# Second-half mixer schedule and FFN-up buffers: paired-column SGU projection, gpsimd queue for the q/k turn, pre-normalised FFN input in the last layer, new placement of the activation tiles

A Trainium2 kernel in Tile, reviewed for correctness before it was run.

## The reference

~~~python
import jax, jax.numpy as jnp
from jax import lax
import numpy as np
D_MODEL = 1024
BATCH = 1
SEQ = 512
DEPTH = 2
RW_HEADS = 8
RW_HEAD_DIM = 64
RW_WIDTH = RW_HEADS * RW_HEAD_DIM
RW_DECAY_RANK = 64
RW_ICLR_RANK = 64
RW_GATE_RANK = 128
RW_COLS = 3 * RW_WIDTH + RW_DECAY_RANK + RW_ICLR_RANK + RW_GATE_RANK
RW_GN_EPS = 64e-5
RET_HEADS = 4
RET_QK_DIM = 64
RET_V_DIM = 128
RET_QK_WIDTH = RET_HEADS * RET_QK_DIM
RET_V_WIDTH = RET_HEADS * RET_V_DIM
RET_COLS = 2 * RET_QK_WIDTH + 2 * RET_V_WIDTH
RET_CHUNK = 128
ROPE_BASE = 10000.0
SG_GROUPS = 4
SG_CHUNK = 128
SG_WIDTH = 512
SG_GROUP_DIM = SG_WIDTH // SG_GROUPS
SG_COLS = 2 * SG_WIDTH
N_BRANCH = 3
BRANCH_WIDTH = 512
GATE_COLS = N_BRANCH * D_MODEL
IN_COLS = RW_COLS + RET_COLS + SG_COLS + GATE_COLS
D_FF = 2816
CONV_WIDTH = 3
EPS = 1e-6
kernel_name = "hybrid_rwkv7_retention_sgu_gated_merge"
def rmsnorm(x, g):
    xf = x.astype(jnp.float32)
    y = xf * lax.rsqrt(jnp.mean(xf * xf, axis=-1, keepdims=True) + EPS) * g.astype(jnp.float32)
    return y.astype(x.dtype)
def rwkv7_scan(r, w, k, v, kk, a):
    B, S, H, N = r.shape
    def step(state, inp):
        r_t, w_t, k_t, v_t, kk_t, a_t = inp
        sa = jnp.einsum('bhvk,bhk->bhv', state, -kk_t)
        state = (state * w_t[:, :, None, :]
                 + sa[..., None] * (kk_t * a_t)[:, :, None, :]
                 + v_t[..., None] * k_t[:, :, None, :])
        y = jnp.einsum('bhvk,bhk->bhv', state, r_t)
        return state, y
    xs = tuple(jnp.moveaxis(t.astype(jnp.float32), 1, 0) for t in (r, w, k, v, kk, a))
    s0 = jnp.zeros((B, H, N, N), jnp.float32)
    _, ys = lax.scan(step, s0, xs)
    return jnp.moveaxis(ys, 0, 1)
def rwkv7_branch(p, mu, w0, w_up, a0, a_up, g_up, k_k, k_a, r_k, lnx_g, lnx_b):
    B, S, _ = p.shape
    p_prev = jnp.pad(p, ((0, 0), (1, 0), (0, 0)))[:, :S]
    p = p + mu * (p_prev - p)
    cuts = [RW_WIDTH, 2 * RW_WIDTH, 3 * RW_WIDTH, 3 * RW_WIDTH + RW_DECAY_RANK,
            3 * RW_WIDTH + RW_DECAY_RANK + RW_ICLR_RANK]
    r, k, v, wd, ad, gd = jnp.split(p, cuts, axis=-1)
    w = -jax.nn.softplus(-(w0 + jnp.tanh(wd) @ w_up)) - 0.5
    decay = jnp.exp(-jnp.exp(w.astype(jnp.float32)))
    a = jax.nn.sigmoid(a0 + ad @ a_up)
    g = jax.nn.sigmoid(gd) @ g_up
    kk = (k * k_k).astype(jnp.float32)
    k = k * (1.0 + (a - 1.0) * k_a)
    def heads(t):
        return t.reshape(B, S, RW_HEADS, RW_HEAD_DIM)
    r, k, v, decay, a, kk = map(heads, (r, k, v, decay, a, kk))
    kk = kk / jnp.maximum(jnp.sqrt(jnp.sum(kk * kk, axis=-1, keepdims=True)), 1e-12)
    y = rwkv7_scan(r, decay, k, v, kk, a)
    mean = jnp.mean(y, axis=-1, keepdims=True)
    var = jnp.mean(jnp.square(y - mean), axis=-1, keepdims=True)
    y = (y - mean) * lax.rsqrt(var + RW_GN_EPS) * lnx_g + lnx_b
    y = y + jnp.sum(r * k * r_k, axis=-1, keepdims=True) * v
    return (y.reshape(B, S, RW_WIDTH) * g).astype(p.dtype)
def rotary(t, cos, sin):
    t1, t2 = jnp.split(t, 2, axis=-1)
    c = cos[None, :, None, :]
    s = sin[None, :, None, :]
    return jnp.concatenate([t1 * c - t2 * s, t2 * c + t1 * s], axis=-1)
def retention_branch(p, cos, sin):
    B, S, _ = p.shape
    nC = S // RET_CHUNK
    q, k, v, g = jnp.split(p, [RET_QK_WIDTH, 2 * RET_QK_WIDTH, 2 * RET_QK_WIDTH + RET_V_WIDTH], axis=-1)
    q = rotary(q.reshape(B, S, RET_HEADS, RET_QK_DIM), cos, sin)
    k = rotary(k.reshape(B, S, RET_HEADS, RET_QK_DIM), cos, sin) * (RET_QK_DIM ** -0.5)
    v = v.reshape(B, S, RET_HEADS, RET_V_DIM)
    def chunks(t):
        return t.reshape(B, nC, RET_CHUNK, RET_HEADS, t.shape[-1]).transpose(0, 3, 1, 2, 4)
    qc, kc, vc = chunks(q), chunks(k), chunks(v)
    log_gamma = jnp.log(1.0 - 2.0 ** (-5.0 - jnp.arange(RET_HEADS, dtype=jnp.float32)))
    pos = jnp.arange(RET_CHUNK, dtype=jnp.float32)
    diff = pos[:, None] - pos[None, :]
    decay_in = jnp.where(diff[None] >= 0,
                         jnp.exp(jnp.maximum(diff, 0.0)[None] * log_gamma[:, None, None]), 0.0)
    scores = jnp.einsum('bhnid,bhnjd->bhnij', qc, kc) * decay_in[:, None]
    inner = jnp.einsum('bhnij,bhnje->bhnie', scores, vc)
    k_dec = jnp.exp((RET_CHUNK - 1.0 - pos)[None] * log_gamma[:, None])
    kv = jnp.einsum('bhnjd,bhnje,hj->nbhde', kc, vc, k_dec).astype(jnp.float32)
    chunk_decay = jnp.exp(RET_CHUNK * log_gamma)[None, :, None, None]
    def step(R, kv_n):
        return R * chunk_decay + kv_n, R
    _, R_prev = lax.scan(step, jnp.zeros((B, RET_HEADS, RET_QK_DIM, RET_V_DIM), jnp.float32), kv)
    q_dec = jnp.exp((pos + 1.0)[None] * log_gamma[:, None])
    cross = jnp.einsum('bhnid,nbhde,hi->bhnie', qc, R_prev, q_dec)
    y = (inner + cross).transpose(0, 2, 3, 1, 4).reshape(B, S, RET_HEADS, RET_V_DIM)
    y = y * lax.rsqrt(jnp.mean(y * y, axis=-1, keepdims=True) + EPS)
    return (y.reshape(B, S, RET_V_WIDTH) * jax.nn.silu(g)).astype(p.dtype)
def sgu_branch(p, ln_g, ln_b, w_s, b_s):
    B, S, _ = p.shape
    nC = S // SG_CHUNK
    z = jax.nn.gelu(p, approximate=False)
    u, v = jnp.split(z, 2, axis=-1)
    vf = v.astype(jnp.float32)
    mean = jnp.mean(vf, axis=-1, keepdims=True)
    var = jnp.mean(jnp.square(vf - mean), axis=-1, keepdims=True)
    v = ((vf - mean) * lax.rsqrt(var + EPS) * ln_g + ln_b).astype(p.dtype)
    vc = v.reshape(B, nC, SG_CHUNK, SG_GROUPS, SG_GROUP_DIM)
    causal = jnp.tril(jnp.ones((SG_CHUNK, SG_CHUNK), dtype=bool))
    w = jnp.where(causal[None], w_s, 0.0)
    mixed = jnp.einsum('gij,bnjgd->bnigd', w, vc) + b_s.T[:, :, None]
    return u * mixed.reshape(B, S, SG_WIDTH)
def conv_ffn(h, w_up, conv_w, conv_b, w_down):
    S = h.shape[1]
    u = h @ w_up
    up = jnp.pad(u, ((0, 0), (CONV_WIDTH - 1, 0), (0, 0)))
    c = conv_b
    for j in range(CONV_WIDTH):
        c = c + conv_w[j] * up[:, j:j + S]
    gate, val = jnp.split(c, 2, axis=-1)
    return (jax.nn.silu(gate) * val) @ w_down
def _normal(k, shape, scale):
    return scale * jax.random.normal(k, shape, jnp.float32)
def setup_inputs(seed: int = 0) -> dict:
    key = jax.random.key(seed)
    ks = jax.random.split(key, 32)
    L = DEPTH
    f32 = jnp.float32
    return {
        "x": jax.random.normal(ks[0], (BATCH, SEQ, D_MODEL), f32),
        "norm1_g": 1.0 + _normal(ks[1], (L, D_MODEL), 0.05),
        "w_in": _normal(ks[2], (L, D_MODEL, IN_COLS), D_MODEL ** -0.5),
        "rw_mu": jax.random.uniform(ks[3], (L, RW_COLS), f32),
        "rw_w0": jax.random.uniform(ks[4], (L, RW_WIDTH), f32, -6.0, 1.0),
        "rw_w_up": _normal(ks[5], (L, RW_DECAY_RANK, RW_WIDTH), 0.1 * RW_DECAY_RANK ** -0.5),
        "rw_a0": _normal(ks[6], (L, RW_WIDTH), 0.1),
        "rw_a_up": _normal(ks[7], (L, RW_ICLR_RANK, RW_WIDTH), 0.3 * RW_ICLR_RANK ** -0.5),
        "rw_g_up": _normal(ks[8], (L, RW_GATE_RANK, RW_WIDTH), RW_GATE_RANK ** -0.5),
        "rw_k_k": 0.85 + _normal(ks[9], (L, RW_WIDTH), 0.05),
        "rw_k_a": 1.0 + _normal(ks[10], (L, RW_WIDTH), 0.05),
        "rw_r_k": _normal(ks[11], (L, RW_HEADS, RW_HEAD_DIM), 0.1),
        "rw_lnx_g": 1.0 + _normal(ks[12], (L, RW_HEADS, RW_HEAD_DIM), 0.05),
        "rw_lnx_b": _normal(ks[13], (L, RW_HEADS, RW_HEAD_DIM), 0.02),
        "sg_ln_g": 1.0 + _normal(ks[14], (L, SG_WIDTH), 0.05),
        "sg_ln_b": _normal(ks[15], (L, SG_WIDTH), 0.02),
        "sg_w_s": _normal(ks[16], (L, SG_GROUPS, SG_CHUNK, SG_CHUNK), SG_CHUNK ** -0.5),
        "sg_b": 1.0 + _normal(ks[17], (L, SG_GROUPS, SG_CHUNK), 0.1),
        "w_branch": _normal(ks[18], (L, N_BRANCH, BRANCH_WIDTH, D_MODEL), BRANCH_WIDTH ** -0.5),
        "w_out": _normal(ks[19], (L, D_MODEL, D_MODEL), 0.5 * D_MODEL ** -0.5),
        "norm2_g": 1.0 + _normal(ks[20], (L, D_MODEL), 0.05),
        "ffn_w_up": _normal(ks[21], (L, D_MODEL, 2 * D_FF), D_MODEL ** -0.5),
        "ffn_conv_w": _normal(ks[22], (L, CONV_WIDTH, 2 * D_FF), CONV_WIDTH ** -0.5),
        "ffn_conv_b": _normal(ks[23], (L, 2 * D_FF), 0.02),
        "ffn_w_down": _normal(ks[24], (L, D_FF, D_MODEL), 0.5 * D_FF ** -0.5),
        "final_g": 1.0 + _normal(ks[25], (D_MODEL,), 0.05),
    }
def reference(x, norm1_g, w_in, rw_mu, rw_w0, rw_w_up, rw_a0, rw_a_up, rw_g_up, rw_k_k, rw_k_a,
              rw_r_k, rw_lnx_g, rw_lnx_b, sg_ln_g, sg_ln_b, sg_w_s, sg_b, w_branch, w_out,
              norm2_g, ffn_w_up, ffn_conv_w, ffn_conv_b, ffn_w_down, final_g):
    B, S, _ = x.shape
    inv_freq = 1.0 / (ROPE_BASE ** jnp.linspace(0.0, 1.0, RET_QK_DIM // 2, dtype=jnp.float32))
    ang = jnp.arange(S, dtype=jnp.float32)[:, None] * inv_freq[None, :]
    cos, sin = jnp.cos(ang), jnp.sin(ang)
    in_cuts = [RW_COLS, RW_COLS + RET_COLS, RW_COLS + RET_COLS + SG_COLS]
    for l in range(DEPTH):
        h = rmsnorm(x, norm1_g[l])
        p = h @ w_in[l]
        p_rw, p_ret, p_sg, gate_logits = jnp.split(p, in_cuts, axis=-1)
        y_rw = rwkv7_branch(p_rw, rw_mu[l], rw_w0[l], rw_w_up[l], rw_a0[l], rw_a_up[l], rw_g_up[l],
                            rw_k_k[l], rw_k_a[l], rw_r_k[l], rw_lnx_g[l], rw_lnx_b[l])
        y_ret = retention_branch(p_ret, cos, sin)
        y_sg = sgu_branch(p_sg, sg_ln_g[l], sg_ln_b[l], sg_w_s[l], sg_b[l])
        branches = jnp.stack([y_rw, y_ret, y_sg], axis=2)
        proj = jnp.einsum('bsgc,gcd->bsgd', branches, w_branch[l])
        gates = jax.nn.sigmoid(gate_logits.reshape(B, S, N_BRANCH, D_MODEL))
        x = x + jnp.sum(gates * proj, axis=2) @ w_out[l]
        x = x + conv_ffn(rmsnorm(x, norm2_g[l]), ffn_w_up[l], ffn_conv_w[l], ffn_conv_b[l], ffn_w_down[l])
    return rmsnorm(x, final_g)
_drawn_inputs = setup_inputs
def setup_inputs(seed=0):
    import zlib
    import numpy as np
    out = dict(_drawn_inputs(seed))
    spreads = {}
    factors = {'rw_w_up': 8.0,
     'rw_a0': 6.153,
     'rw_k_k': 6.454,
     'rw_k_a': 5.313,
     'rw_lnx_g': 5.555,
     'rw_lnx_b': 8.0,
     'sg_ln_g': 6.454,
     'sg_ln_b': 24.82,
     'ffn_conv_b': 4.939,
     'sg_b': 3.161,
     'norm2_g': 2.828}
    for name, (base, spread) in spreads.items():
        noise = np.random.default_rng([zlib.crc32(name.encode()), seed]).standard_normal(out[name].shape)
        drawn = base * np.exp(spread * noise) if base else spread * noise
        out[name] = __import__('jax').numpy.asarray(drawn.astype(out[name].dtype))
    for name, factor in factors.items():
        out[name] = (out[name] * factor).astype(out[name].dtype)
    return out
~~~

## The kernel before

This version passed the check below.

Parts that the change does not touch are left out, as marked.

~~~python
import math
from contextlib import ExitStack, nullcontext, suppress
import numpy as np
import concourse.bass as bass
from concourse import mybir
F32 = mybir.dt.float32
F32R = mybir.dt.float32r
AF = mybir.ActivationFunctionType
ALU = mybir.AluOpType
AX = mybir.AxisListType
ADD, SUB, MUL, POW, MAX = ALU.add, ALU.subtract, ALU.mult, ALU.pow, ALU.max
L = 2
D = 1024
S = 512
NC = 4
NFF = 22
DFF = 2816
RWC, RETC, SGC = 1792, 1536, 1024
NU, NR, NFP = 31, 16, 39
FIRST = (12, 4, 0, 8)
FILL = (36, 2, 1)
KEPT = 6
SEQ = "0 H 0 S 0 U S U S 0 S 0 0 S 2 2 Y 0 0 2 1 2 1 2 1 2 1 2 1 2 1 1 1"
NRAW = 3
RING = 4096
AHEAD = {None: 2, "p": 4, "r": 3, "f": 3, "u": 5, "q": 4}
DEEP = 6
EXP_HALF = math.exp(-0.5)
PC = {}
# ... lines 30 to 34 left out
NPC = _o
CC = {}
# ... lines 37 to 40 left out
NCC = _o
class Emit:
    def __init__(self, ctx, tc, a, plan=None):
# ... lines 44 to 47 left out
        tp = lambda n, b, **k: ctx.enter_context(tc.tile_pool(name=n, bufs=b, **k))
# ... lines 49 to 61 left out
    def u(self, shape=(128, 512), dt=F32, n="u"):
        return self.up.tile(list(shape), dt, name=self.nm(n), tag="u")
    def acc(self, shape=(128, 512)):
        return self.pa.tile(list(shape), F32, name=self.nm("acc"), tag="acc")
    def sm(self, shape=(128, 512)):
        return self.ps.tile(list(shape), F32, name=self.nm("sm"), tag="sm")
    def small(self, shape, n="s", bufs=None):
        kw = {} if bufs is None else {"bufs": bufs}
        return self.sp.tile(list(shape), F32, name=self.nm(n), tag=n, **kw)
    def rw(self, shape, n, bufs):
        return self.rwp.tile(list(shape), F32, name=self.nm(n), tag=n, bufs=bufs)
    def r(self, shape=(128, 512), dt=F32, n="r"):
        return self.rg.tile(list(shape), dt, name=self.nm(n), tag="r")
    def unit(self, name, l, i, c0, n=512):
        at = len(self.used)
        self.used.append((name, l, i, c0, n, self.pool))
        if self.plan is None:
            self.load(self.used[at])
            self.part(self.used[at])
            return self.parts.pop()
        assert self.plan[at] == self.used[at]
        done = 0
        while self.npart < len(self.plan):
            u = self.plan[self.npart]
            if u[5] == "p" and done > 1 and self.npart > at:
                break
            done += 1
            if self.npart > at and (self.npart - at > AHEAD[u[5]] or u[5] == "f" and self.fp is None):
                break
            while self.nraw < len(self.plan) and self.nraw < self.npart + (DEEP if self.plan[self.nraw][5] == "q" else NRAW):
                self.load(self.plan[self.nraw])
            self.part(u)
# ... lines 94 to 97 left out
    def load(self, u):
        name, l, i, c0, n, _ = u
        raw = self.u(n="wr") if u[5] == "q" and self.nraw % 2 else self.wp.tile([128, 512], F32, name=self.nm("wr"), tag="wr", bufs=NRAW)
        src = self.tsum[(l, *i)] if name == "tsum" else self.a[name][l, i]
        with self.tc.high_priority():
            self.kept(self.nc.sync.dma_start(raw[:, :n], src[:, c0:c0 + n]))
        self.raws.append(raw)
        self.nraw += 1
    def part(self, u):
        raw, n, pool = self.raws.pop(0), u[4], u[5]
        self.turn = (self.turn + 1) % 5 if pool in ("p", "q") else 4
        if pool is None or self.turn < 3:
            hi, lo = [self.wp.tile([128, 512], F32R, name=self.nm(t), tag=t, bufs=3) for t in ("wh", "wl")]
        else:
            hi, lo = [{"f": self.f, "r": self.r, "u": self.u, "p": self.u, "q": self.u}[pool](dt=F32R, n=t) for t in ("sh", "sl")]
        with self.tc.high_priority() if pool in (None, "p", "q") else nullcontext():
            self.kept(self.nc.scalar.copy(hi[:, :n], raw[:, :n]))
            self.kept(self.nc.vector.tensor_tensor(lo[:, :n], raw[:, :n], hi[:, :n], op=SUB))
        self.parts.append((hi, lo))
        self.npart += 1
    def split(self, src, al=None):
        al = al or self.u
        hi, lo = al(dt=F32R, n="hi"), al(dt=F32R, n="lo")
        self.nc.scalar.copy(hi, src)
        self.nc.vector.tensor_tensor(lo, src, hi, op=SUB)
        return hi, lo
    def mm3(self, ps, w, x, start, stop, **kw):
        (wh, wl), (xh, xl) = w, x
        def mm(*x, **y):
            i = self.nc.tensor.matmul(*x, **y, **kw)
            if self.pin:
                self.tc.keep_in_program_order(i)
        mm(ps, wh, xl, start=start, stop=False)
        mm(ps, wh, xh, start=False, stop=False)
        mm(ps, wl, xh, start=False, stop=stop)
    def matF(self, ps, w, xs):
        for _ in self.matFg(ps, w, xs):
            pass
    def matFg(self, ps, w, xs):
        K = len(xs)
        for k0 in range(0, K, 4):
            nk = min(4, K - k0)
            hi, lo = self.unit(*w[:3], w[3] + k0 * 128, nk * 128)
            for j in range(nk):
                k = k0 + j
                sl = slice(j * 128, j * 128 + 128)
                self.mm3(ps, (hi[:, sl], lo[:, sl]), xs[k], k == 0, k == K - 1)
            yield
    def colF(self, l, idx):
        ps = self.acc()
        self.matF(ps, ("wall", l, idx, 0), self.h)
        return ps
    def supK(self, l, idx):
        pss = [self.acc() for _ in range(NC)]
        for k in range(8):
            w = self.unit("wall", l, idx + k // 2, k % 2 * 512)
            xh, xl = self.h[k]
            for c in range(NC):
                cs = slice(c * 128, c * 128 + 128)
                self.mm3(pss[c], (xh[:, cs], xl[:, cs]), w, k == 0, k == 7)
            if k < 7:
                yield
        return pss
    def supT(self, l, idx):
        w = [self.unit("wall", l, idx + k // 2, k % 2 * 512) for k in range(8)]
        for c in range(NC):
            ps = self.acc()
            for k in range(8):
                (wh, wl), (xh, xl) = w[k], self.h[k]
                xh, xl = xh[:, c * 128:c * 128 + 128], xl[:, c * 128:c * 128 + 128]
                self.mm3(ps, (xh, xl), (wh, wl), k == 0, k == 7)
            yield c, ps
    def norm_z(self, st, xj, gname):
        g = self.p(gname, len(st["z"]))
        hi, lo = self.u(dt=F32R, n="hi"), self.u(dt=F32R, n="lo")
        self.kept(self.nc.scalar.activation(hi, xj, AF.Copy, scale=g))
        self.kept(self.nc.vector.scalar_tensor_tensor(lo, xj, g, hi, op0=MUL, op1=SUB))
        st["z"].append((hi, lo))
    def norm_sq(self, st, xj):
        sq = self.u(n="sq")
        self.kept(self.nc.scalar.activation(sq, xj, AF.Square))
        if st["acc"] is not None:
            self.kept(self.nc.vector.tensor_tensor(sq, st["acc"], sq, op=ADD))
        st["acc"] = sq
    def turned(self, o, T, t, q):
        self.nc.vector.transpose(T.rearrange("p (f j d) -> p j f d", j=4, d=32), t.rearrange("p (j f d) -> p j f d", j=4, d=32))
        d = self.trip(T, q)
        for f in range(4):
            q.dma_start(o[32 * f:32 * f + 32, :].rearrange("d (a x) -> d a x", a=4), d[:, f * 128:f * 128 + 128].rearrange("(a d) x -> d a x", d=32))
    def trip(self, t, q):
        d = self.dp.tile([128, 512], F32, name=self.nm("tr"))
        q.dma_start(d, t)
        return d
    def sums(self, l):
        P, V, po = self.nc.gpsimd, self.nc.vector, self.tc.keep_in_program_order
        for q in range(NFF // 2):
            b = [self.pp.tile([128, 512], F32, name=self.nm("pre"), tag="pre") for _ in range(4)]
            for i, t in enumerate(b):
                po(P.dma_start(t, self.a["wdt"][l - 1, 2 * q + i // 2][:, i % 2 * 512:i % 2 * 512 + 512]))
            yield
            for p, o, x, op in ((7, 3, 1, SUB), (5, 1, 0, SUB), (6, 0, 3, ADD), (4, 2, 0, SUB)):
                po(V.tensor_tensor(b[o], b[o], b[x], op=op))
                self.tsum[l, q, p] = self.dp.tile([128, 512], F32, name=self.nm("ts"))
                po(P.dma_start(self.tsum[l, q, p], b[o]))
                if p == 5:
                    yield
            yield
    def presum(self, l, ok=True):
        if ok and l == L - 1:
            next(self.sum, None)
    def norm_new(self):
        return {"z": [], "acc": None}
    def norm_stats(self, st):
        nc = self.nc
        pt = self.sm((128, 4))
        for c in range(NC):
            self.tc.keep_in_program_order(nc.tensor.matmul(pt[:, c:c + 1], st["acc"][:, c * 128:c * 128 + 128], self.c("ones")[:, 0:1], start=True, stop=True))
        ms = self.small((128, 4), "ms")
        nc.vector.tensor_scalar(ms, pt, 1.0 / D, 1e-6, op0=MUL, op1=ADD)
        self.rsT = self.small((128, 4), "rs")
        nc.gpsimd.tensor_tensor(self.rsT, ms, self.c("mhalf")[:, 0:4], op=POW)
    def norm_rows(self):
        pb = self.sm()
        for c in range(NC):
            self.tc.keep_in_program_order(self.nc.tensor.transpose(pb[:, c * 128:c * 128 + 128], self.rsT[:, c:c + 1].to_broadcast([128, 128]), self.c("ident")))
        self.rsF = self.small((128, 512), "rsF", bufs=1)
        self.nc.scalar.copy(self.rsF, pb)
    def norm_bcast(self, st, cols):
        nc, po = self.nc, self.tc.keep_in_program_order
# ... lines 227 to 231 left out
        nc.scalar.activation(rms, pb, AF.Sqrt, scale=1.0 / D, bias=self.c("eps"))
        self.rsF = self.small((128, 512), "rsF", bufs=1)
        for c in range(NC):
            cs = slice(c * 128, c * 128 + 128)
            nc.vector.reciprocal(self.rsF[:, cs], rms[:, cs])
        if cols:
            t = self.u((128, 4, 4, 32), n="rst")
            nc.vector.transpose(t.rearrange("p c b r -> p (c b r)"), self.rsF)
            self.rsT = self.small((128, 4), "rs")
            for b in range(4):
                nc.gpsimd.tensor_copy(self.rsT[32 * b:32 * b + 32, :], t[32 * b:32 * b + 32, :, b, 0])
    def firstK(self, st):
        self.h, self.pin = st["z"], True
        pss = [self.acc() for _ in FIRST]
        for k in range(8):
            if k == 6:
                self.norm_stats(st)
            elif k == 7:
                self.norm_rows()
            hi, lo = self.unit("wk0", 0, k, 0)
            for i, ps in enumerate(pss):
                s = slice(i * 128, i * 128 + 128)
                self.mm3(ps, (hi[:, s], lo[:, s]), self.h[k], k == 0, k == 7)
        self.pin = False
        return pss
    def firstF(self, l, ids, st, at):
        self.h = st["z"]
        pss = [self.acc() for _ in ids]
        gs = [self.matFg(ps, ("wall", l, i, 0), self.h) for ps, i in zip(pss, ids)]
        self.pin = True
        for i, g in enumerate(gs + gs):
            if i == at:
                self.norm_bcast(st, l and ids[0] == 12)
            next(g)
        self.pin = False
        return pss
    def c(self, n):
        i = list(CC).index(n)
        end = list(CC.values())[i + 1] if i + 1 < len(CC) else NCC
        return self.con[:, CC[n]:end]
    def p(self, n, j):
        return self.pc[:, PC[n] + j:PC[n] + j + 1]
    def run(self):
        nc, tc, a, V = self.nc, self.tc, self.a, self.nc.vector
        self.con = self.cp.tile([128, NCC], F32, name="con")
        self.tsum = {}
        self.rst = self.cp.tile([128, 512], F32, name="rst")
        self.bonesR = self.cp.tile([128, 128], F32R, name="bonesR")
        self.ones = self.cp.tile([128, 128], F32R, name="ones")
        V.memset(self.rst, 1.0)
        wu = self.acc()
        for i in range(5):
            nc.tensor.matmul(wu[:, 0:256], self.rst[:, 0:128], self.rst[:, 256:512], start=True, stop=True)
        self.pc = self.sp.tile([128, 64], F32, name="g1", tag="g1", bufs=1)
# ... lines 286 to 288 left out
        with tc.high_priority():
            tc.keep_in_program_order(nc.scalar.dma_start(self.pc[:, 0:8], a["pcols"][0][:, PC["n1"]:PC["n1"] + 8]))
            for j in range(8):
                tc.keep_in_program_order((nc.scalar if j in (1, 3) else nc.sync).dma_start(xs[j], a["xT"][:, j, :]))
                if self.plan and j in (0, 1, 2):
                    self.load(self.plan[self.nraw])
        tc.keep_in_program_order(nc.scalar.copy(self.small((128, 1), "ms"), self.rst[:, 0:1]))
        tc.keep_in_program_order(nc.scalar.copy(self.ones, self.rst[:, 0:128]))
        for step in "z0 w z1 w z2 w z3 s0 s1 w z4 s2 z5 s3 w c z6 s4 w z7 s5 s6 s7 w w".split():
            if step == "w":
                if self.plan:
                    if self.nraw == self.npart:
                        self.load(self.plan[self.nraw])
                    self.part(self.plan[self.npart])
            elif step == "c":
                g1 = self.pc
                self.load_pc(0)
                tc.keep_in_program_order(nc.scalar.dma_start(self.con, a["con"]))
                self.pc, g1 = g1, self.pc
            elif step[0] == "z":
                self.norm_z(st, xs[int(step[1])], "n1")
            else:
                self.norm_sq(st, xs[int(step[1])])
        self.keep, self.pc = False, g1
        xd = [a["xT"][:, j, :] for j in range(8)]
        for l in range(L):
            mg = self.mixer(l, st)
            st = self.norm_new()
            x = self.wout(l, mg, xd, st)
            st["sq"] = self.split(st["acc"])
            act = self.ffn_up(l, st, x if l == L - 1 else None)
            if l == L - 1:
                self.last(act)
            else:
                st = self.norm_new()
                x, xd = self.ffn_down(l, act, x, st)
                st["sq"] = self.split(st["acc"])
            self.rp.__exit__(None, None, None)
            self.fp = None
    def load_pc(self, l):
        self.pc = self.sp.tile([128, NPC], F32, name=self.nm("pc"), tag="pc")
        self.tc.keep_in_program_order(self.nc.scalar.dma_start(self.pc, self.a["pcols"][l]))
    def mixer(self, l, nst):
        self.pool = None
        with self.tc.tile_pool(name=f"rw{l}", bufs=1) as rp:
            self.rwp = rp
            self.filler = self.fillers(l)
            st = self.rwkv(l, nst)
        for _ in self.filler:
            pass
        self.rp = self.tc.tile_pool(name=f"ff{l}", bufs=NFP)
        self.fp = self.rp.__enter__()
        self.gup, self.bs, self.ws = self.f(n="gup"), self.f((128, 4, 128), n="bs"), self.f((128, 4, 128), n="ws")
        with self.tc.high_priority():
            self.nc.sync.dma_start(self.gup, self.a["gup"][l])
        self.nc.sync.dma_start(self.bs.rearrange("p g i -> p (g i)"), self.a["sgb"][l:l + 1, :].to_broadcast([128, 512]))
        self.nc.sync.dma_start(self.ws, self.a["sgw"][l])
        self.pool = "f"
        sg, out = self.sgu_v(l), self.rwkv_out(l, *st)
        self.nc.vector.tensor_tensor(self.ws, self.ws, self.c("le").unsqueeze(1).to_broadcast([128, 4, 128]), op=MUL)
        self.qk = []
        for c in range(NC):
            self.qk.append(self.f(n="qkT"))
            self.turned(self.qk[c], self.f(n="qkt"), self.ro[c], self.nc.sync)
        self.wsp = self.split(self.ws.rearrange("p g i -> p (g i)"), self.f)
        for step in (sg, sg, out, sg, None, out, sg, out, out):
            next(step) if step else self.sgu_bias()
        yrw, ysg, mg, out, m2 = self.yrw, [], [], [], 0
        self.pool = "r"
        rest = self.sgu_u(l, range(2, 4))
        rows = iter([(None, 0, (0, 1)), (0, 1), (1, 2, (2,)), (2, 3, (3,)), (3, None)])
        for step in SEQ.split():
            if step == "S":
                ysg += self.ret_row(*next(rows))
            elif step == "H":
                self.ret_heads()
            elif step == "U":
                next(rest), next(rest)
            elif step == "Y":
                yret = self.ret_out()
            elif step == "0":
                mg.append(self.merge(l, 0, len(mg), yrw))
            elif step == "2":
                mg[m2] = self.merge(l, 2, m2, ysg, mg[m2])
                m2 += 1
            else:
                out.append(self.split(self.merge(l, 1, len(out), yret, mg[len(out)], self.nc.vector), self.f))
        return out
    def fillers(self, l):
        yield from self.gates(l)
        yield from self.ret_proj(l)
        self.ug = []
        yield from self.sgu_u(l, range(2))
    def gates(self, l):
        self.gd = {}
        for br in range(3):
            for m in range(8):
                pg = self.acc()
                g = self.matFg(pg, ("wall", l, 34 + br * 8 + m, 0), self.h)
                next(g)
                yield
                next(g)
                t = self.u(n="gth")
                self.nc.vector.tensor_tensor(t, pg, self.rsF, op=MUL)
                self.nc.scalar.activation(t, t, AF.Tanh, scale=0.5)
                d = self.dp.tile([128, 512], F32, name=self.nm("gd"))
                self.nc.scalar.dma_start(d, t)
                self.gd[br, m] = d
                yield
    def fill(self, n, pin=False):
        self.pin = pin
# ... lines 400 to 402 left out
    def f(self, shape=(128, 512), dt=F32, n="a"):
        return self.fp.tile(list(shape), dt, name=self.nm(n), tag="a")
    def rwkv(self, l, nst):
        nc, V, A, a = self.nc, self.nc.vector, self.nc.scalar, self.a
        T, P = nc.tensor, nc.gpsimd
        q8 = lambda t: t.rearrange("p (c t) -> p c t", t=64)
# ... lines 409 to 419 left out
        po(V.tensor_scalar(nkk, pcol("kk", 4), -0.5, None, op0=MUL))
        n2, pr, sw = self.small((128, 4, 8), "n2"), self.small((128, 4, 16), "pr"), self.small((128, 4, 8), "sw")
        Ws = []
        for i in range(2):
            wua, s = self.u(n="wua"), self.u(dt=F32R, n="wus")
            self.tc.keep_in_program_order(nc.scalar.dma_start(wua, a["wua"][l, i]))
            A.copy(s, wua)
            Ws.append((wua, s))
        ready = dict(zip(FIRST, self.firstF(l, FIRST[:3], nst, 3) if l else self.firstK(nst)))
        for i, (wua, s) in enumerate(Ws):
            self.tc.keep_in_program_order(P.tensor_tensor(s[64:128, :], wua[64:128, :], s[64:128, :], op=SUB))
            Ws[i] = s
        def col(m):
            ps = ready.pop(m) if m in ready else self.colF(l, m)
            p = self.r(n="rwp")
            V.tensor_tensor(p, ps, self.rsF, op=MUL)
            t = self.r(n="rwc")
            A.activation(t, p, AF.Identity, scale=omu[:, m:m + 1])
# ... lines 438 to 453 left out
        GB = self.rwp.tile([128, 32, 128], F32, name=self.nm("GB"))
        F = self.rwp.tile([128, 4, 8], F32, name=self.nm("F"))
        xb, U, St = [self.rwp.tile([128, 4, 64], F32, name=self.nm(n)) for n in ("XB", "U", "S")]
# ... lines 457 to 588 left out
        Q = self.sm((128, 2, 4, 64))
        for m, h in mh:
            mm(Q[hv[h], 1, m, :], Y[m][hv[1 - h], 0, 0:64], vop(hv[1 - h], m, 0), m == 0)
        for c in range(8):
# ... lines 593 to 607 left out
            Q = self.sm((128, 2, 4, 64)) if c < 7 else None
# ... lines 609 to 671 left out
    def solve(self, G, n2, then):
        V, A, T = self.nc.vector, self.nc.scalar, self.nc.tensor
# ... lines 674 to 684 left out
        GD = self.rw((128, 32, 32), "cs", 3)
# ... lines 686 to 688 left out
        NS = self.rw((128, 32, 32), "cs", 3)
        TS = self.rw((128, 32, 32), "cs", 3)
        TMP = self.rwp.tile([128, 288], F32, name=self.nm("TMP"))
# ... lines 692 to 704 left out
        TD = self.rw((128, 32, 32), "cs", 3)
        for e in (slice(0, 16), slice(16, 32)):
            V.transpose(TD[:, :, e].rearrange("p u s -> p s u"), TS[:, :, e].rearrange("p t s -> p s t"))
        TT = self.rw((128, 32, 32), "cs", 3)
# ... lines 709 to 776 left out
    def rotate(self, l, qs, tabs):
        nc, V, a, po = self.nc, self.nc.vector, self.a, self.tc.keep_in_program_order
        for c in range(NC):
# ... lines 780 to 787 left out
            po(V.tensor_tensor(b[:, :, 0, :], src[:, :, 1, :], Ss, op=MUL))
            yield
            po(V.tensor_tensor(b[:, :, 1, :], src[:, :, 0, :], Ss, op=MUL))
            po(V.tensor_tensor(ov[:, :, 0, :], ov[:, :, 0, :], b[:, :, 0, :], op=SUB))
            po(V.tensor_tensor(ov[:, :, 1, :], ov[:, :, 1, :], b[:, :, 1, :], op=ADD))
            self.ro.append(o)
            yield
    def ret_heads(self):
        A, V = self.nc.scalar, self.nc.vector
        self.qF, self.kF = [], []
        for c in range(NC):
            t = self.r((128, 4, 4, 32), n="qF")
            A.copy(t, self.qk[c].rearrange("p (a j d) -> p j a d", j=4, d=32))
            t = t.rearrange("p j a d -> p j (a d)")
            self.qF.append(t[:, 0:2])
            self.kF.append(t[:, 2:4])
        del self.qk
        self.kd = []
        for c in range(NC - 1):
            kd = self.r((128, 4, 64), n="kd")
            V.tensor_tensor(kd, self.ro[c][:, 256:512].rearrange("p (h d) -> p h d", d=64),
                            self.c("kdec").unsqueeze(2).to_broadcast([128, 4, 64]), op=MUL)
            self.kd.append(kd)
    def ret_row(self, read, score, gates=()):
        nc, V, A, T, po = self.nc, self.nc.vector, self.nc.scalar, self.nc.tensor, self.tc.keep_in_program_order
        hv = [slice(0, 64), slice(64, 128)]
        out = [self.sgu_out(g) for g in gates]
        R, X, hd = self.R, [self.sm((128, 4, 128)) for _ in range(2)], [(j, h) for j in range(2) for h in range(2)]
        new = [True, True]
        def mm(h, i, lhsT, rhs, stop=True):
            po(T.matmul(X[h][:, i, :], lhsT, rhs, start=new[h], stop=stop, skip_group_check=True))
            new[h] = False
        if read is not None:
            v, g = self.vt[read], self.yg[read]
            for j, h in hd:
                i = 2 * j + h
                mm(h, j, self.sc[:, j, h, :], v[:, 128 * i:128 * i + 128], read == 0)
            for j, h in hd if read else ():
                mm(h, j, self.qF[read][hv[h], j, :], self.Rc[hv[h], j, :])
        if score is not None:
            for j, h in hd:
                mm(h, 2 + j, self.kF[score][hv[h], j, :], self.qF[score][hv[h], j, :])
        if read is not None:
            y = self.u((128, 2, 2, 128), n="ry")
            for h in range(2):
                A.copy(y[:, :, h, :], X[h][:, 0:2, :])
        if score is not None:
            sc = self.u((128, 2, 2, 128), n="sc")
            rm = self.c("rmask").rearrange("p (j h i) -> p j h i", h=2, i=128)
            for h in range(2):
                V.tensor_tensor(sc[:, :, h, :], X[h][:, 2:4, :], rm[:, :, h, :], op=MUL)
            self.sc, self.Rc = sc, R
            if score < NC - 1:
                kd, v = self.kd.pop(0), self.vt[score]
                pk = self.sm((128, 2, 128))
# ... lines 843 to 851 left out
                self.R = Rn
        if read is not None:
            y = y.rearrange("p j h e -> p (j h) e")
            sq = self.u((128, 4, 128), n="rsq")
            A.activation(sq, y, AF.Square)
            ss = self.small((128, 4), "rss")
            V.tensor_reduce(ss, sq, axis=AX.X, op=ADD)
            V.tensor_scalar(ss, ss, 4.0 / 128, 4e-6, op0=MUL, op1=ADD)
            rr = self.small((128, 4), "rrr")
            nc.gpsimd.tensor_tensor(rr, ss, self.c("mhalf")[:, 0:4], op=POW)
            for i in range(4):
                o = g[:, 128 * i:128 * i + 128]
                V.scalar_tensor_tensor(o, y[:, i, :], rr[:, i:i + 1], o, op0=MUL, op1=MUL)
        return out
    def ret_out(self):
        out = []
        for h in range(4):
            pt = self.sm()
            for c in range(NC):
                self.tc.keep_in_program_order(self.nc.tensor.transpose(pt[:, c * 128:c * 128 + 128], self.yg[c][:, h * 128:h * 128 + 128], self.c("ident")))
            out.append(self.split(pt, self.f))
        return out
    def sgu_v(self, l):
        nc, V, A, a = self.nc, self.nc.vector, self.nc.scalar, self.a
        self.vg = []
        for c, ps in self.supT(l, 30):
            v = self.r(n="sgv")
            A.activation(v, ps, AF.Gelu, scale=self.rsT[:, c:c + 1])
            st = self.small((128, 6), "bst")
            V.bn_stats(st, v)
            mv = self.small((128, 2), "bmv")
            V.bn_aggr(mv, st)
            ve = self.small((128, 1), "bve")
            V.tensor_scalar(ve, mv[:, 1:2], 1e-6, None, op0=ADD)
            rs = self.small((128, 1), "brs")
            nc.gpsimd.tensor_tensor(rs, ve, self.c("mhalf")[:, 0:1], op=POW)
            V.tensor_scalar(v, v, mv[:, 0:1], rs[:, 0:1], op0=SUB, op1=MUL)
            self.vg.append(v)
            yield
    def sgu_u(self, l, gs):
        for g in gs:
            pu = self.acc()
            f = self.matFg(pu, ("wall", l, 26 + g, 0), self.h)
            next(f)
            yield
            next(f)
            ug = self.u(n="sgu")
            self.nc.vector.tensor_tensor(ug, pu, self.rsF, op=MUL)
            self.nc.scalar.activation(ug, ug, AF.Gelu)
            self.ug.append(ug)
            yield
    def sgu_bias(self):
        nc, V = self.nc, self.nc.vector
        bs = self.bs
        pb = self.sm((128, 4, 128))
# ... lines 907 to 910 left out
    def sgu_out(self, g):
        V, T = self.nc.vector, self.nc.tensor
        pm = self.sm((128, 4, 128))
        for c in range(NC):
            self.tc.keep_in_program_order(T.matmul(pm[:, c, :], self.vg[c][:, g * 128:g * 128 + 128], self.ws[:, g, :], start=True, stop=True))
        t = self.u((128, 4, 128), n="sgm")
        V.scalar_tensor_tensor(t, pm, self.p("sg", g), self.bs[:, g, :].unsqueeze(1).to_broadcast([128, 4, 128]), op0=MUL, op1=ADD)
        t2 = t.rearrange("p c i -> p (c i)")
        V.tensor_tensor(t2, t2, self.ug[g], op=MUL)
        return self.split(t2, self.f)
    def merge(self, l, br, m, y, sum=None, add=None):
        nc = self.nc
        t = self.f(n="gth")
        nc.gpsimd.dma_start(t, self.gd[br, m])
        ps = self.acc()
        self.matF(ps, ("wall", l, 58 + br * 4 + m // 2, m % 2 * 512), y)
        nc.vector.scalar_tensor_tensor(t, t, 1.0, ps, op0=ADD, op1=MUL)
        if sum is None:
            return t
        (add or nc.gpsimd).tensor_tensor(sum, sum, t, op=ADD)
        return sum
    def wout(self, l, mg, xd, st):
        nc, V = self.nc, self.nc.vector
        out = []
        for m in range(8):
            xi = self.u(n="xi")
            nc.sync.dma_start(xi, xd[m])
            ps = self.acc()
            self.matF(ps, ("wall", l, 70 + m, 0), mg)
            V.scalar_tensor_tensor(xi, ps, 0.5, xi, op0=MUL, op1=ADD)
            out.append(xi)
            self.norm_z(st, xi, "n2")
            self.norm_sq(st, xi)
        return out
    def ffn_up(self, l, st, x):
        nc, V, A = self.nc, self.nc.vector, self.nc.scalar
        nt = [0]
        self.xt = []
        def at(**kw):
            nt[0] += 1
            return (self.f if nt[0] <= NFP else self.r)(dt=F32R, n="ah")
        act, pair = [], []
        first = self.firstF(l, (78, 79, 80), st, 3)
        self.sum = self.sums(l)
        self.presum(l)
        for i in range(NFF):
            if x and i % 2 == 1 and i < 17:
                o = self.r(n="xt")
                self.turned(o, self.r(n="xT"), x[i // 2], nc.gpsimd)
                self.xt.append(o.rearrange("p (a c d) -> p c a d", c=4, d=32))
            cs = []
            self.keep = l == L - 1 and i > 1
            for j in (i, NFF + i):
                ps = first.pop(0) if first else self.colF(l, 78 + 2 * i + (j >= NFF))
                if pair:
                    act.append(self.halves(*pair, i // 2 - 1, at))
                    pair = []
                u = self.u(n="fu")
                V.tensor_tensor(u, ps, self.rsF, op=MUL)
                t = self.u(n="cv")
                A.activation(t, u, AF.Identity, scale=self.p("cw2", j), bias=self.p("cb", j))
                V.scalar_tensor_tensor(t[:, 1:], u[:, :511], self.p("cw1", j), t[:, 1:], op0=MUL, op1=ADD)
                V.scalar_tensor_tensor(t[:, 2:], u[:, :510], self.p("cw0", j), t[:, 2:], op0=MUL, op1=ADD)
                cs.append(t)
                self.presum(l, i < NFF - 2 and (i % 2 or j > i))
            g, v = cs
            th = self.u(n="fth")
            A.activation(th, g, AF.Silu)
            V.scalar_tensor_tensor(th, th, 2.0, v, op0=MUL, op1=MUL)
            if l < L - 1:
                act.append(self.split(th, at))
            elif i % 2 == 0:
                even = th
            else:
                pair = [even, th]
        self.keep = False
        if pair:
            act.append(self.halves(*pair, NFF // 2 - 1, at))
        return act
    def halves(self, a, b, q, at):
        V, P, h = self.nc.vector, self.nc.gpsimd, [slice(0, 256), slice(256, 512)]
        s, d = [self.wp.tile([128, 512], F32, name=self.nm(t), tag=t, bufs=3) for t in ("wh", "wl")]
        ab = self.dp.tile([128, 512], F32, name=self.nm("ab"))
        if q % 2 == 0:
            self.s4 = self.dp.tile([128, 512], F32, name=self.nm("s4"))
        P.dma_start(ab[:, h[0]], a[:, h[0]])
        P.dma_start(ab[:, h[1]], b[:, h[0]])
        V.tensor_tensor(s[:, h[0]], a[:, h[1]], b[:, h[1]], op=ADD)
        V.tensor_tensor(s[:, h[1]], s[:, h[0]], a[:, h[0]], op=SUB)
        V.tensor_tensor(d[:, h[0]], b[:, h[0]], s[:, h[1]], op=SUB)
        P.dma_start(self.s4[:, h[q % 2]], d[:, h[0]])
        V.tensor_tensor(d[:, h[1]], a[:, h[0]], a[:, h[1]], op=SUB)
        t = hi, lo = at(), at()
        for o, x in ((h[0], d[:, h[1]]), (h[1], b[:, h[1]])):
            self.nc.scalar.copy(hi[:, o], x)
            V.tensor_tensor(lo[:, o], x, hi[:, o], op=SUB)
        return self.split(s, at), t, ab, self.s4
    def ffn_down(self, l, act, x, st):
        nc, V = self.nc, self.nc.vector
        self.load_pc(l + 1)
        xd = []
        for m in range(8):
            ps = self.acc()
            self.matF(ps, ("wdn", l, m, 0), act)
            V.scalar_tensor_tensor(x[m], ps, 0.5, x[m], op0=MUL, op1=ADD)
            self.norm_z(st, x[m], "n1")
            self.norm_sq(st, x[m])
            d = self.dp.tile([128, 512], F32, name=self.nm("xd"))
            nc.gpsimd.dma_start(d, x[m])
            xd.append(d)
        return x, xd
    def last(self, act):
        nc, V, A, P, po = self.nc, self.nc.vector, self.nc.scalar, self.nc.gpsimd, self.tc.keep_in_program_order
        Q, H = NFF // 2, [slice(0, 512), slice(512, 1024)]
        fg = [self.u(n="fg") for _ in range(2)]
        ss, bias = self.small((128, NC), "fss", 1), self.small((128, NC), "fbi", 1)
        self.pin = True
        def unit(p, q):
            if p > 3:
                return self.unit("tsum", L - 1, (q, p), 0)
            return self.unit("wdt", 0, 2 * q + (p > 1), 512 * (p == 3))
        def prod(ps, x, at, r, w, first, end, **kw):
            cs = slice(at + 128 * r, at + 128 * r + 128)
            self.mm3(ps, (x[0][:, cs], x[1][:, cs]), w, first, end, **kw)
        def fetch(src, n):
            o = self.u(n="sp")
            po(nc.sync.dma_start(o[:, :n], src[:, :n]))
            return o, n
        def both(o, n):
            hi, lo = self.f(dt=F32R, n="hi"), self.f(dt=F32R, n="lo")
            po(A.copy(hi[:, :n], o[:, :n]))
            po(V.tensor_tensor(lo[:, :n], o[:, :n], hi[:, :n], op=SUB))
            return hi, lo
        def side(i):
            if i % 4 == 1 and i // 4 < Q:
                raws.append(fetch(act[i // 4][2], 512))
            if i % 8 == 3 and i // 8 < 5:
                raws.append(fetch(act[i // 4 + 1][3], 512))
            if i == 42:
                raws.append(fetch(act[Q - 1][3], 256))
            if i >= 8 and i % 4 == 0:
                ab.append(both(*raws.pop(0)))
            if i >= 10 and i % 8 == 2 and len(s4) < 5:
                s4.append(both(*raws.pop(0)))
        def half(ps):
# ... lines 1056 to 1069 left out
        def factor(s, b):
# ... lines 1071 to 1073 left out
            return rs
        pss = {p: [(self.acc if p in (7, 5) else self.sm)() for _ in range(2)] for p in (7, 5, 6, 4)}
        self.pool, ab, s4, e1, f0, raws, n = "q", [], [], [], [], [], 0
        for q in range(Q):
# ... lines 1078 to 1190 left out
_INV_FREQ = [float.fromhex(s) for s in (
# ... lines 1192 to 1224 left out
def _chunks(w):
    K, N = w.shape
# ... lines 1227 to 1266 left out
def kernel(**inputs):
# ... lines 1268 to 1272 left out
    for last in (False, True):
        nc = _bacc.Bacc("TRN2", target_bir_lowering=False, num_devices=1, dynamic_dma_scratch_size=RING)
        args = {n: nc.dram_tensor(n, v.shape, F32, kind="ExternalInput").ap() for n, v in arrays.items()}
        args["out"] = nc.dram_tensor("out", (NC, 128, D), F32, kind="ExternalOutput").ap()
# ... lines 1277 to 1286 left out
~~~

## The change

The SGU value projection now works on two column blocks at once, so matmuls start as each weight unit arrives. The second pair is spread over extra generator steps, interleaved with the RWKV output. The q/k turn moves its DMAs to the gpsimd queue. In the last layer, the FFN input is renormalised once into split tiles, so later columns skip the per-column multiply by `rsF`. The activation splits are distributed anew over the `f`, `u` and `r` pools to make room.

~~~diff
--- before.py
+++ after.py
@@ -158,16 +158,21 @@
             if k < 7:
                 yield
         return pss
     def supT(self, l, idx):
-        w = [self.unit("wall", l, idx + k // 2, k % 2 * 512) for k in range(8)]
-        for c in range(NC):
-            ps = self.acc()
+        w = []
+        for cs in ((0, 1), (2, 3)):
+            pss = [self.acc() for _ in cs]
             for k in range(8):
-                (wh, wl), (xh, xl) = w[k], self.h[k]
-                xh, xl = xh[:, c * 128:c * 128 + 128], xl[:, c * 128:c * 128 + 128]
-                self.mm3(ps, (xh, xl), (wh, wl), k == 0, k == 7)
-            yield c, ps
+                if len(w) == k:
+                    w.append(self.unit("wall", l, idx + k // 2, k % 2 * 512))
+                xh, xl = self.h[k]
+                for ps, c in zip(pss, cs):
+                    self.mm3(ps, (xh[:, c * 128:c * 128 + 128], xl[:, c * 128:c * 128 + 128]), w[k], k == 0, k == 7)
+                if cs[0] and k in (2, 5):
+                    yield None, None
+            for c in cs:
+                yield c, pss[c % 2]
     def norm_z(self, st, xj, gname):
         g = self.p(gname, len(st["z"]))
         hi, lo = self.u(dt=F32R, n="hi"), self.u(dt=F32R, n="lo")
         self.kept(self.nc.scalar.activation(hi, xj, AF.Copy, scale=g))
@@ -315,9 +320,9 @@
             mg = self.mixer(l, st)
             st = self.norm_new()
             x = self.wout(l, mg, xd, st)
             st["sq"] = self.split(st["acc"])
-            act = self.ffn_up(l, st, x if l == L - 1 else None)
+            act = self.ffn_up(l, st, x)
             if l == L - 1:
                 self.last(act)
             else:
                 st = self.norm_new()
@@ -348,11 +353,11 @@
         self.nc.vector.tensor_tensor(self.ws, self.ws, self.c("le").unsqueeze(1).to_broadcast([128, 4, 128]), op=MUL)
         self.qk = []
         for c in range(NC):
             self.qk.append(self.f(n="qkT"))
-            self.turned(self.qk[c], self.f(n="qkt"), self.ro[c], self.nc.sync)
+            self.turned(self.qk[c], self.f(n="qkt"), self.ro[c], self.nc.gpsimd)
         self.wsp = self.split(self.ws.rearrange("p g i -> p (g i)"), self.f)
-        for step in (sg, sg, out, sg, None, out, sg, out, out):
+        for step in (sg, sg, out, sg, out, sg, None, out, sg, out, sg):
             next(step) if step else self.sgu_bias()
         yrw, ysg, mg, out, m2 = self.yrw, [], [], [], 0
         self.pool = "r"
         rest = self.sgu_u(l, range(2, 4))
@@ -874,8 +879,11 @@
     def sgu_v(self, l):
         nc, V, A, a = self.nc, self.nc.vector, self.nc.scalar, self.a
         self.vg = []
         for c, ps in self.supT(l, 30):
+            if ps is None:
+                yield
+                continue
             v = self.r(n="sgv")
             A.activation(v, ps, AF.Gelu, scale=self.rsT[:, c:c + 1])
             st = self.small((128, 6), "bst")
             V.bn_stats(st, v)
@@ -947,15 +955,17 @@
         nt = [0]
         self.xt = []
         def at(**kw):
             nt[0] += 1
-            return (self.f if nt[0] <= NFP else self.r)(dt=F32R, n="ah")
+            own = (self.u if 8 < nt[0] <= 24 else self.f) if l == L - 1 else self.f
+            return (own if nt[0] < 4 * (NFF // 2) else self.r)(dt=F32R, n="ah")
         act, pair = [], []
         first = self.firstF(l, (78, 79, 80), st, 3)
         self.sum = self.sums(l)
         self.presum(l)
+        zn = []
         for i in range(NFF):
-            if x and i % 2 == 1 and i < 17:
+            if l == L - 1 and i % 2 == 1 and i < 17:
                 o = self.r(n="xt")
                 self.turned(o, self.r(n="xT"), x[i // 2], nc.gpsimd)
                 self.xt.append(o.rearrange("p (a c d) -> p c a d", c=4, d=32))
             cs = []
@@ -964,10 +974,17 @@
                 ps = first.pop(0) if first else self.colF(l, 78 + 2 * i + (j >= NFF))
                 if pair:
                     act.append(self.halves(*pair, i // 2 - 1, at))
                     pair = []
-                u = self.u(n="fu")
-                V.tensor_tensor(u, ps, self.rsF, op=MUL)
+                if l < L - 1 or 2 * i + (j > i) < 10:
+                    u = self.u(n="fu")
+                    V.tensor_tensor(u, ps, self.rsF, op=MUL)
+                    if l == L - 1 and not first:
+                        zn.append(self.renorm(x[len(zn)], len(zn)))
+                        if len(zn) == 8:
+                            self.h = zn
+                else:
+                    u = ps
                 t = self.u(n="cv")
                 A.activation(t, u, AF.Identity, scale=self.p("cw2", j), bias=self.p("cb", j))
                 V.scalar_tensor_tensor(t[:, 1:], u[:, :511], self.p("cw1", j), t[:, 1:], op0=MUL, op1=ADD)
                 V.scalar_tensor_tensor(t[:, 2:], u[:, :510], self.p("cw0", j), t[:, 2:], op0=MUL, op1=ADD)
@@ -986,8 +1003,12 @@
         self.keep = False
         if pair:
             act.append(self.halves(*pair, NFF // 2 - 1, at))
         return act
+    def renorm(self, x, k):
+        t = self.u(n="zn")
+        self.nc.vector.scalar_tensor_tensor(t, x, self.p("n2", k), self.rsF, op0=MUL, op1=MUL)
+        return self.split(t, self.f)
     def halves(self, a, b, q, at):
         V, P, h = self.nc.vector, self.nc.gpsimd, [slice(0, 256), slice(256, 512)]
         s, d = [self.wp.tile([128, 512], F32, name=self.nm(t), tag=t, bufs=3) for t in ("wh", "wl")]
         ab = self.dp.tile([128, 512], F32, name=self.nm("ab"))
~~~

## The check

The check is the build for the chip, then a run in the instruction-level simulator with its race detector on. The run must end, and the outputs must be finite and agree with the reference within bounds. The ways it can end:

A. it passes
B. a data race: two accesses to the same memory (SBUF, PSUM or DRAM) that nothing orders, a PSUM bank conflict among them
C. a semaphore race: a wait that different increments can meet, or an increment or clear that is not ordered with a wait and can change what the wait sees
D. deadlock or hang: instructions wait on each other for ever, whether the build finds the cycle, the simulator stops, or the run times out
E. NaN or inf turns up in an output or on the way
F. wrong values: finite, but they differ from the reference by more than the check allows
G. a read of memory that was never written or still holds another tile's data, or an access out of bounds
H. the build refuses the kernel: no space, an operand or instruction that the hardware rules do not allow, or a check of the builder such as low-precision accumulation
I. the chip stops the program with an error

## The review, before the run

**Activation tiles in `ffn_up` (least trust).** `at` used to choose `self.f if nt[0] <= NFP else self.r`, which tied the choice to the pool size. It now chooses `own if nt[0] < 4 * (NFF // 2) else self.r`, a bound of 44. `NFP` is still 39, and the pool is still `tile_pool(name=f"ff{l}", bufs=NFP)` with the single tag `"a"`.

Layer 0:
- `l < L - 1` runs `act.append(self.split(th, at))` 22 times, and `split` calls `al` twice. That makes 44 tiles, with `own` always `self.f`.
- Tiles 1 to 43 therefore go to `f` and one goes to `r`. Before, 39 went to `f` and 5 to `r`.
- Tile 40 is the `lo` of `act[19]`. It needs a slot that one of tiles 1 to 39 must give up.

Can an earlier tile be released in time?
- Each one is read by `self.matF(ps, ("wdn", l, m, 0), act)` for all m from 0 to 7, so its last reader is in group m = 7.
- Reordering could run early k steps of several groups, but each group holds an `acc` bank until its full 22-term sum is evacuated.
- `last` holds four `sm` and four `acc` tiles open together, which fills the eight banks. So `acc` has at most four.
- Group 4 cannot write until one of groups 0 to 3 finishes. None can finish without `act[19]`'s `lo`, `act[20]` and `act[21]`.
- The cycle closes: tile 40 waits for a slot, the slot for group 7, group 7 for a bank, the bank for tile 40. No other holder of `f` slots can help, since the mixer's tiles are already gone by then.

Layer 1:
- Tiles 9 to 24 go to `u`, so 27 go to `f`, plus 16 from eight `renorm` splits.
- Through q = 9 that is 24 + 16 = 40 against 39. The fortieth, the `lo` of `split(s, at)`, waits for a `zn` tile.
- The last reader of that `zn` tile is a column matmul that does not depend on the waiting `lo`, and the `halves` operations are not pinned. It is tight but can drain.
- `u` holds 16 activations plus a shrinking set of `x` tiles out of 31. This is also tight.

**`supT` and `sgu_v`.** The yields are c0, c1, None, None, c2, c3, which is six. The new step tuple has six `sg` and four `out`. `pss[c % 2]` selects correctly, and `cs[0]` is 0 for the first pair. All eight units are still requested inside the first `next(sg)`, so plan order and the `AHEAD` prefetch do not move. Two `acc` banks stay open across `out` steps; two remain. Each accumulator has its own bank, so interleaving two groups does not clear the other's `has_written` bits. The Trainium skill's page "PSUM — Partial Sum Buffer" makes the clear per bank and quadrant. Safe.

**q/k turn on gpsimd.** These are plain DMAs through a DRAM tile that Tile tracks. The same helper already runs on `nc.gpsimd` in `ffn_up`. There is no cast and no DMA transpose. Safe.

**Renormalised input.** `first` is empty after the third column, so columns 2 to 9 build eight `zn` entries. `self.h = zn` takes effect from column 10, and `2 * i + (j > i) < 10` stops the `rsF` multiply at the same column. `renorm` computes x · n2 · rsF, which is what the unscaled `h` and the later multiply gave. With `u = ps`, each `scalar_tensor_tensor` has one PSUM tensor input, which VectorE allows. Numerics are sound.

**Passing `x` always.** The only use for turning is now guarded by `l == L - 1`. Safe.

**Races and unwritten reads.** There is no manual semaphore, and Tile orders conflicting accesses, two TensorE instructions by queue order only. All four `vg` entries exist before `sgu_out`.

Chances: A 7%, B 1%, C 1%, D 86%, E 0.5%, F 1.5%, G 1%, H 1.5%, I 0.5%.

Forecast: D

## The result

The version deadlocked.

~~~text
DeadlockException: Deadlock detected!
Tile ah_1526_7283 (needed by I-7285, InstTensorTensor from kernel.py::122) is waiting for a slot of tag 'a' of pool 'ff0' (bufs=39); all of that tag's slots are held by ah_1133_5552, ah_1134_5553, ah_1147_5608, ah_1148_5609, ah_1168_5701, ah_1169_5702, ah_1189_5794, ah_1190_5795, ah_1210_5887, ah_1211_5888, ah_1231_5980, ah_1232_5981, ah_1252_6073, ah_1253_6074, ah_1273_6166, ah_1274_6167, ah_1294_6259, ah_1295_6260, ah_1315_6352, ah_1316_6353, ah_1336_6445, ah_1337_6446, ah_1357_6538, ah_1358_6539, ah_1378_6631, ah_1379_6632, ah_1399_6724, ah_1400_6725, ah_1420_6817, ah_1421_6818, ah_1441_691 [cut]
Tile wr_1574_7493 (needed by I-7494, InstDMACopy from kernel.py::103) is waiting for a slot of tag 'wr' of pool 'wp' (bufs=3); all of that tag's slots are held by wr_1558_7423, wr_1561_7441, wr_1571_7475.
If the tiles on a line above must be live at the same time, raise bufs= for their tag or give some of them another tag.
  line 1298, in kernel: with suppress(_Noted), _tile.TileContext(nc, schedule_with_timeline_sim=True) as tc, ExitStack() as ctx:
~~~

## The repair

A later version passed the same check. Against the failing version:

~~~diff
--- before.py
+++ after.py
@@ -951,19 +951,19 @@
             self.norm_sq(st, xi)
         return out
     def ffn_up(self, l, st, x):
         nc, V, A = self.nc, self.nc.vector, self.nc.scalar
         nt = [0]
         self.xt = []
         def at(**kw):
             nt[0] += 1
             own = (self.u if 8 < nt[0] <= 24 else self.f) if l == L - 1 else self.f
-            return (own if nt[0] < 4 * (NFF // 2) else self.r)(dt=F32R, n="ah")
+            return (own if nt[0] <= NFP else self.r)(dt=F32R, n="ah")
         act, pair = [], []
         first = self.firstF(l, (78, 79, 80), st, 3)
         self.sum = self.sums(l)
         self.presum(l)
         zn = []
         for i in range(NFF):
             if l == L - 1 and i % 2 == 1 and i < 17:
                 o = self.r(n="xt")
                 self.turned(o, self.r(n="xT"), x[i // 2], nc.gpsimd)
@@ -999,19 +999,19 @@
             elif i % 2 == 0:
                 even = th
             else:
                 pair = [even, th]
         self.keep = False
         if pair:
             act.append(self.halves(*pair, NFF // 2 - 1, at))
         return act
     def renorm(self, x, k):
-        t = self.u(n="zn")
+        t = self.r(n="zt")
         self.nc.vector.scalar_tensor_tensor(t, x, self.p("n2", k), self.rsF, op0=MUL, op1=MUL)
         return self.split(t, self.f)
     def halves(self, a, b, q, at):
         V, P, h = self.nc.vector, self.nc.gpsimd, [slice(0, 256), slice(256, 512)]
         s, d = [self.wp.tile([128, 512], F32, name=self.nm(t), tag=t, bufs=3) for t in ("wh", "wl")]
         ab = self.dp.tile([128, 512], F32, name=self.nm("ab"))
         if q % 2 == 0:
             self.s4 = self.dp.tile([128, 512], F32, name=self.nm("s4"))
         P.dma_start(ab[:, h[0]], a[:, h[0]])
~~~

## Which parts matter

Each of these was run through the same check:

- only the part of the repair at lines 960 to 960 (from `return (own if nt[0] < 4 * (NFF // 2) else self.r)(dt=F32R, n="ah")`) of the failing version: passed the check
- only the part of the repair at lines 1008 to 1008 (from `t = self.u(n="zn")`) of the failing version: deadlocked, as before

## Why

**The fault.** It is the bound in `at`: `return (own if nt[0] < 4 * (NFF // 2) else self.r)(dt=F32R, n="ah")`. `4 * (NFF // 2)` is 44. In layer 0 `own` is always `self.f`, so tiles 1 to 43 go to tag `a` of pool `ff0`, which has `bufs=NFP`, that is 39. The former condition `nt[0] <= NFP` sent tiles 40 to 44 to `r`.

**Which tile waits.** Layer 0 appends one `self.split(th, at)` per trip of `i`, two tiles each, 22 trips. In the tool's list the pairs start at ah_1133 (`act[0]`) and ah_1147 (`act[1]`), then step by 21. That puts `act[19]` at 1147 + 18 × 21 = 1525 and 1526. The waiter `ah_1526_7283` is thus the `lo` of `act[19]`, tile 40. Line 122 counts out to the subtraction in `split`. The list is cut at the first tile of `act[15]`; 38 tiles of earlier pairs plus the `hi` of `act[19]` make 39.

**Why no slot comes back.** In code order, the holders (tiles 1 to 39) are written first and the waiter next. The holders' last readers come later still: `self.matF(ps, ("wdn", l, m, 0), act)` runs for m = 0 to 7, and each m reads every pair. A holder is released only after group m = 7 has read it. Group m = 0 itself needs tile 40 to finish. Tile 40 waits for the holders' slots, and their readers wait, through the earlier groups, for tile 40.

**What keeps group 7 from running ahead.** By the same count `act[21]` is 1567 and 1568. Tile 44 is 1568, in tag `r`, and its subtraction reads tile 43, which is queued in tag `a` behind tile 40. Tiles of one tag are first written in code order, so every later `r` tile waits behind tile 44.

`ffn_down` then makes its `pc` and `acc` tiles, and the first `unit` call loads wr_1571. It then splits the oldest raw into two `r` tiles, and the next load is wr_1574. Those two splits would be 1572 and 1573, after tile 44. So the three raws held (wr_1558, wr_1561, wr_1571) cannot be split, which is the second line of the message. That line is a consequence. The numbering is inferred, because `nm` and the pool lines are left out. With at most four `acc` banks, group 4 would be blocked as well.

**The repair.** The line at 960, `return (own if nt[0] <= NFP else self.r)(dt=F32R, n="ah")`, passed alone. Tiles 40 to 44 go to `r` again, so the 44 tiles that must live together have 39 + 5 places. It cures the shortage and does not merely hide it. In layer 1 it also leaves 8 + 15 activation tiles in `f`; with 16 tiles from `renorm` that is 39.

The line at 1008, from `t = self.u(n="zn")` to `t = self.r(n="zt")`, deadlocked alone. `renorm` is called only for `l == L - 1`, so it cannot affect `ff0`. It has nothing to do with this fault.

With line 960 alone, the changes to `supT`, the step tuple, the q/k turn and `renorm` all passed. They are not at fault.

**Not settled.** Whether layer 1 of the failing version would also have stopped is unknown: there 27 activation tiles and 16 `renorm` tiles share 39 slots. No run isolates it.

## On a chip

The builder stops at the `TileContext`, so no program reaches the chip. The objection is to a real shortage: 43 tiles must be live together in 39 slots, and instructions that waited in this order could never proceed. The Trainium skill's page "Debugging Trainium Hangs" gives an unsatisfiable set of dependencies as a cause of hangs; no run on a chip is shown.

## The review in hindsight

The review chose D and named the line, the layer and the tile. The deciding step was to compare the new bound 44 with the unchanged `bufs=NFP` and to count "Tile 40 is the `lo` of `act[19]`". The tool's tile numbers agree. It then placed the last readers at m = 7 and asked whether those readers could run early, rather than stopping at 40 > 39.

One consequence was not followed. The review closed the cycle through `acc` banks: "Group 4 cannot write until one of groups 0 to 3 finishes." That holds, but by the tile numbers the stop comes sooner. The review noted that one tile goes to `r` and did not follow it. Tile 44 needs tile 43, and the weight splits made later in tag `r` queue behind tile 44. `split` and the else branch of `part` show this, and it accounts for the `wr` line.

Its verdict on layer 1, "It is tight but can drain", has not been tested in the failing version.

## What to carry to other kernels

When a condition that picks a pool is rewritten, compare its new bound with the `bufs` of that pool for every caller and every layer. Here the bound of 44 puts 43 tiles that must live together on layer 0's 39 slots; for layer 1, with 27 activation and 16 `renorm` tiles, the outcome was not settled. For each tile over the limit, find the last reader of the holders and ask whether that reader depends on the waiting tile. Also follow what is queued behind the waiter in the same tag and in any second tag its result feeds, since one blocked tile can stop an unrelated stream such as weight loads.
